# Two hybrid attention and mixture-of-experts layers with RMS-normalized output

A Trainium2 kernel in Tile, and a series of changes to it. Each change is traced through the code, then its result is given.

The residual stream for 256 rows stays in SBUF as `xr`, two row blocks of 128 partitions by 1024 columns, and `build` runs phases A to F over it. Projections split operands into a high and a low part, accumulate three matmuls per step in PSUM banks, and hand each bank to an `evac` function, which reads it with vector or scalar instructions. RMS statistics are gathered by halves: `half_squares(h)` sums squares of 512 columns into a four-column `ss` tile kept in `sums`, and `mean_squares` joins the halves before `power` raises the mean to -0.5 on GpSimd. Tiles of a tag share a fixed number of slots, and Tile derives the waits between engines from the recorded reads and writes of each tile. The end of phase E multiplies the first 512 columns by the final gain; phase F applies the row statistic to both halves and the gain to the second, and stores `out` in four pieces.

## The inputs

The reference program's inputs, by name, type and shape:

~~~text
x: float32 [1, 256, 1024]
mem: float32 [1, 256, 1024]
norm_g: float32 [2, 1024]
final_g: float32 [1024]
mem_norm_g: float32 [1024]
rel_bias: float32 [32, 12]
ev_w_in: float32 [1, 1024, 5120]
ev_pool_w: float32 [1, 4, 192, 192]
ev_pool_scale: float32 [1, 768]
ev_w_mem_kv: float32 [1, 1024, 1024]
ev_w_out: float32 [1, 2048, 1024]
od_w_in: float32 [1, 1024, 5668]
od_cmp_pe: float32 [1, 2, 32, 128]
od_cmp_w1: float32 [1, 2, 4096, 256]
od_cmp_b1: float32 [1, 2, 256]
od_cmp_w2: float32 [1, 2, 256, 128]
od_w_mem_kv: float32 [1, 1024, 1024]
od_w_out: float32 [1, 2048, 1024]
p_2: float32 [2, 1, 256, 256]
norm_mix_2: float32 [2, 1024]
w_in_2: float32 [2, 1024, 4256]
na_rpb_2: float32 [2, 8, 15, 31]
mla_q_norm_2: float32 [2, 384]
mla_wq_up_2: float32 [2, 384, 768]
mla_kv_norm_2: float32 [2, 256]
mla_wkv_up_2: float32 [2, 256, 1024]
w_na_o_2: float32 [2, 512, 1024]
w_mla_o_2: float32 [2, 512, 1024]
w_out_2: float32 [2, 1024, 1024]
norm_moe_2: float32 [2, 1024]
w_router_2: float32 [2, 1024, 16]
moe_w1_2: float32 [2, 16, 1024, 1024]
moe_w3_2: float32 [2, 16, 1024, 1024]
moe_w2_2: float32 [2, 16, 1024, 1024]
norm_ple_2: float32 [2, 1024]
ple_gate_w_2: float32 [2, 1024, 1024]
ple_w_2: float32 [2, 256, 1024]
norm_final_2: float32 [1024]
~~~

## The kernel

This version passes the check below. Parts that the changes do not touch are left out, as marked.

~~~python
import math
from contextlib import ExitStack, nullcontext
import numpy as np
import concourse.bass as bass
import concourse.tile as tile
from concourse import mybir
F32 = mybir.dt.float32
FR = mybir.dt.float32r
BF = mybir.dt.bfloat16
AF = mybir.ActivationFunctionType
OP = mybir.AluOpType
AX = mybir.AxisListType
P = 128
S = 256
D = 1024
EPS = 1e-6
BIGM = 1e30
NS = 19
def fr(ap):
    return ap.bitcast(FR)
def shape_constants():
    f = np.float32
# ... lines 23 to 68 left out
    def __init__(self, tiles):
        self.tiles = tiles
    def __getitem__(self, at):
        return self.tiles[at[1]][at[0], at[2]]
# ... lines 73 to 93 left out
GAINS = [
# ... lines 95 to 99 left out
GOFF = {key: sum(n for _, _, n in GAINS[:i]) for i, (key, _, _) in enumerate(GAINS)}
NCP = 481 + sum(n for _, _, n in GAINS)
def packed(given):
    given["rpb_rev"] = np.ascontiguousarray(given["na_rpb_2"].reshape(1, -1)[:, ::-1])
    cols = [np.asarray(given[name]).reshape(n, P).T for _, name, n in GAINS]
    return np.ascontiguousarray(np.concatenate([given["c_pack"]] + cols, 1))
def build(tc, A, out, phases="ABCDEF", taps=None, log=None, order=None, plan=None):
    nc = tc.nc
    V, AC, G, T, SY = nc.vector, nc.scalar, nc.gpsimd, nc.tensor, nc.sync
    with ExitStack() as ctx:
        slots = ctx.enter_context(tc.tile_pool(name="slots", bufs=NS))
        cp = ctx.enter_context(tc.tile_pool(name="cp", bufs=1))
        hp = ctx.enter_context(tc.tile_pool(name="hp", bufs=3))
        wp = ctx.enter_context(tc.tile_pool(name="wp", bufs=1))
        pp = ctx.enter_context(tc.tile_pool(name="pp", bufs=1, space=bass.MemoryType.PSUM))
        dp = ctx.enter_context(tc.tile_pool(name="dp", bufs=1, space=bass.MemoryType.DRAM))
        uid = [0]
        def nm(s):
            uid[0] += 1
            return f"{s}_{uid[0]}"
        def bank(name="b", tag="d"):
            bufs = {"d": 3, "s": 2, "t": 2, "o": 1}[tag]
            return pp.tile([P, 512], F32, tag=tag, bufs=bufs, name=nm(name))
        def small(n, name="s"):
            for size, bufs in ((8, 24), (32, 8), (64, 3), (128, 3), (256, 3)):
                if n <= size:
                    return wp.tile([P, size], F32, tag=f"sm{size}", bufs=bufs, name=nm(name))[:, 0:n]
        def w2(name, tag):
            return wp.tile([P, 512], F32, tag=tag, bufs={"p": 2, "pt": 2, "g": 2}[tag], name=nm(name))
# ... lines 129 to 132 left out
        def s8(name):
            live[0] += 1
            assert log is not None or live[0] <= NS, (name, live[0])
            if name[:2] != "w_":
                event(1, 0)
            return slots.tile([P, 2048], F32, tag="s8", name=nm(name))
        def free(n=1):
            live[0] -= n
            event(-n, 0)
# ... lines 142 to 148 left out
        def add_load(key, src, kc, n):
            assert kc * n <= 2048
            specs[key] = (src, kc, n)
# ... lines 152 to 158 left out
        def load_beside(key):
            src, kc, n = specs[key]
            beside[key] = []
            for k, tag in zip(range(kc), ("wh", "wl")):
                t = hp.tile([P, 1024], F32, tag=tag, name=nm("w_" + key))[:, :n]
                SY.dma_start(t, src[:, k, :])
                beside[key].append(t)
# ... lines 166 to 173 left out
        def done(key):
            if key in beside:
                return
            del ring[key]
            live[0] -= 1
            event(0, 1)
        def rows(ap, r0, n, c0, w):
            return ap[r0 : r0 + n, c0 : c0 + w].rearrange("(k p) n -> p k n", p=P)
        def load_b(key, W, c0, n, kc=8):
            for i in range(n // 256):
                add_load(f"{key}.{i}", rows(W, 0, kc * P, c0 + 256 * i, 256), kc, 256)
        def load_a(key, W, c0, n, kc=8, step=4):
            for i in range(0, kc, step):
                add_load(f"{key}.{i // step}", rows(W, i * P, step * P, c0, n), step, n)
        xr = cp.tile([P, 2, D], F32, name="xr")
        for tt in range(2):
            SY.dma_start(xr[:, tt, :], A["x"][0, tt * P : tt * P + P, :])
        cpk = cp.tile([P, NCP], F32, name="cpk")
# ... lines 192 to 198 left out
        mhalf = cp.tile([P, 16], F32, name="mhalf")
        G.memset(mhalf, -0.5)
        junk = cp.tile([P, 256], F32, name="junk")
        rows_r = cp.tile([P, 256], F32, name="rows_r")
# ... lines 203 to 205 left out
        def gc(key, i):
            o = GOFF[key] + i
            return gcol[:, o : o + 1]
        def rstd_of(ss, n, width):
            m = small(n, "ms")
            V.tensor_scalar(m, ss, 1.0 / width, EPS, op0=OP.mult, op1=OP.add)
            r = small(n, "rstd")
            G.tensor_tensor(r, m, mhalf[:, 0:n], op=OP.pow)
            return r
# ... lines 215 to 224 left out
        sums = {}
        def half_squares(h, src=None, key="x"):
            if h == 0:
                sums[key] = small(4, "ss")
            for tt in range(2):
                x_ = xr[:, tt, 512 * h : 512 * h + 512] if src is None else src[tt]
                AC.activation(junk.bitcast(BF), x_, AF.Square, accum_out=sums[key][:, 2 * h + tt : 2 * h + tt + 1])
            if h == 0:
                V.tensor_scalar(sums[key][:, 0:2], sums[key][:, 0:2], 1.0 / D, EPS, op0=OP.mult, op1=OP.add)
        def mean_squares(key="x"):
            ss = sums.pop(key)
            m = small(2, "ms")
            V.scalar_tensor_tensor(m, ss[:, 2:4], 1.0 / D, ss[:, 0:2], op0=OP.mult, op1=OP.add)
            return m
        def power(m):
            r = small(2, "rstd")
            sums["pow"] = G.tensor_tensor(r, m, mhalf[:, 0:2], op=OP.pow).ins
            return r
        def rstd_x():
            if "x" not in sums:
                half_squares(0)
                half_squares(1)
            return power(mean_squares())
# ... lines 248 to 274 left out
        def ch(t, nk=8):
            return t[:, 0 : nk * 256].rearrange("p (k t) -> p k t", t=256)
        def back(ap, start, step, n):
            return bass.AP(ap.tensor, ap.offset + start, [list(ap.ap[0]), [-step, n]])
        def flat2(ap):
            return ap.rearrange("p m t -> p (m t)")
# ... lines 281 to 283 left out
            def prep(k0):
                if k0 in (0, 2):
                    sl = slice(0, 256) if k0 == 0 else slice(256, 1024)
                    AC.activation(xn[0][:, sl], src2[0][:, sl], AF.Copy, scale=r[:, 0:1])
                    V.tensor_scalar(xn[1][:, sl], src2[1][:, sl], r[:, 1:2], None, op0=OP.mult)
            return xn, prep
        class Raw:
            def __init__(self, gkey, gi, name):
                self.uh, self.ul = ch(s8(name + "h")), ch(s8(name + "l"))
                self.gain = lambda k: gc(gkey, gi * 8 + k)
                self.u = ([self.uh], [self.ul])
            def half(self, h, src2=None):
                src2 = [xr[:, 0, :], xr[:, 1, :]] if src2 is None else src2
                sl = slice(4 * h, 4 * h + 4)
                return transposed_split(
                    [t[:, 512 * h : 512 * h + 512] for t in src2],
                    4,
                    lambda k: self.gain(4 * h + k),
                    self.uh[:, sl, :],
                    self.ul[:, sl, :],
                )
# ... lines 305 to 315 left out
        def split(src):
            a, b = src.shape[1], src.shape[2]
            h, l = (
                hp.tile([P, 1024], F32, tag=t, name=nm(t))[:, : a * b].rearrange("p (a b) -> p a b", a=a)
                for t in ("wh", "wl")
            )
            with behind(0):
                AC.activation(fr(h), src, AF.Copy)
            with behind(1):
                V.tensor_tensor(fr(l), src, h, op=OP.subtract)
            return fr(h), fr(l)
        marks = [[], []]
        def behind(engine):
            m = marks[engine]
            return tc.issue_after(m.pop(0)) if m else nullcontext()
        def uc(u, k):
            return fr(u[0][k // 8][:, k % 8, :]), fr(u[1][k // 8][:, k % 8, :])
# ... lines 333 to 353 left out
        def mm_a_acc(banks, w, n, u, ku, first, last):
            kc = w.shape[1]
            step = 2 if n > 256 else 4
            for k0 in range(0, kc, step):
                ks = min(step, kc - k0)
                h, l = split(w[:, k0 : k0 + ks, :])
                for tt in range(2):
                    o = banks[tt][:, :n]
                    sl = slice(tt * 128, tt * 128 + 128)
                    for j in range(ks):
                        a_h, a_l = uc(u, ku + k0 + j)
                        st, sp = first and k0 + j == 0, last and k0 + j == kc - 1
                        T.matmul(o, a_h[:, sl], h[:, j, :], start=st, stop=False)
                        T.matmul(o, a_h[:, sl], l[:, j, :], start=False, stop=False)
                        T.matmul(o, a_l[:, sl], h[:, j, :], start=False, stop=sp)
        def proj_a(keys, u, evac, kus=None, tag="d"):
            banks = [bank("ma", tag), bank("ma", tag)]
            ku = 0
            for i, key in enumerate(keys):
                w = get(key)
                n = w.shape[2]
                mm_a_acc(banks, w, n, u, ku if kus is None else kus[i], i == 0, i == len(keys) - 1)
                ku += w.shape[1]
                done(key)
            for tt in range(2):
                evac(tt, banks[tt][:, :n])
        def parts(key, n):
            return [f"{key}.{i}" for i in range(n)]
        def copy_b(dst, off=0, scale=None, eng="act"):
            def ev(ct, ps, m):
                d = dst[:, off + ct : off + ct + m, :]
                if eng == "act":
                    AC.activation(d, ps, AF.Copy, scale=1.0 if scale is None else scale)
                elif scale is None:
                    V.tensor_copy(d, ps)
                else:
                    V.tensor_scalar(d, ps, scale, None, op0=OP.mult)
            return ev
        def copy_a(dst, eng="dve", r=None):
            def ev(tt, ps):
                if eng == "act":
                    AC.activation(dst(tt), ps, AF.Copy, scale=1.0 if r is None else r[:, tt : tt + 1])
                elif r is None:
                    V.tensor_copy(dst(tt), ps)
                else:
                    V.tensor_scalar(dst(tt), ps, r[:, tt : tt + 1], None, op0=OP.mult)
            return ev
        def softmax_rows(sc, p, nb=None):
            mn, sm, rc = small(1, "mn"), small(1, "sum"), small(1, "rc")
            if nb is None:
                V.tensor_reduce(mn, sc, axis=AX.X, op=OP.min)
                AC.activation(p, sc, AF.Exp, bias=mn, scale=-1.0, accum_out=sm)
            else:
                V.tensor_tensor_reduce(p, sc, nb, 1.0, 3e38, OP.add, OP.min, mn)
                AC.activation(p, p, AF.Exp, bias=mn, scale=-1.0, accum_out=sm)
            V.reciprocal(rc, sm)
            V.tensor_scalar(p, p, rc, None, op0=OP.mult)
            return p
        def pT_of(ptiles, eng="act"):
# ... lines 413 to 421 left out
            if eng == "act":
                AC.activation(r, b, AF.Copy)
            else:
                V.tensor_copy(r, b)
            return r.rearrange("p (s t) -> p s t", s=2)
        def out_proj(key, u, korder, after):
            for h in range(2):
                def ev(tt, ps, h=h):
                    xs = xr[:, tt, h * 512 : (h + 1) * 512]
                    V.tensor_tensor(xs, ps, xs, op=OP.add)
                proj_a([f"{key}{h}.{g}" for g in korder], u, ev, [4 * g for g in korder])
                after(h)
        def load_out(key, W, korder):
            for h in range(2):
                for g in korder:
                    add_load(f"{key}{h}.{g}", rows(W, 512 * g, 512, 512 * h, 512), 4, 512)
        class Gated:
            def __init__(self, name):
                self.raw = [ch(s8(name + "r0")), ch(s8(name + "r1"))]
                self.sg = [ch(s8(name + "g0")), ch(s8(name + "g1"))]
                self.name = name
                self.yh, self.yl = [None, None], [None, None]
            def outputs(self, half):
                self.yh[half] = ch(s8(f"{self.name}h{half}"))
                self.yl[half] = ch(s8(f"{self.name}l{half}"))
            def r(self, c, n=1):
                return self.raw[c // 8][:, c % 8 : c % 8 + n, :]
            def g(self, c, n=1):
                return self.sg[c // 8][:, c % 8 : c % 8 + n, :]
            def gate(self, key, c):
                def ev(ct, ps, m):
                    th = w2("th", "g").rearrange("p (m t) -> p m t", m=2)
                    AC.activation(th, ps, AF.Tanh, scale=0.5)
                    V.scalar_tensor_tensor(self.g(c, 2), th, 1.0, ps, op0=OP.add, op1=OP.mult)
                proj_b([key], self.u, ev)
            def finish(self, c):
                r, g = flat2(self.r(c, 2)), flat2(self.g(c, 2))
                V.scalar_tensor_tensor(g, r, 0.5, g, op0=OP.mult, op1=OP.mult)
                h, l = (flat2(t[c // 8][:, c % 8 : c % 8 + 2, :]) for t in (self.yh, self.yl))
                AC.activation(fr(h), g, AF.Copy)
                G.tensor_tensor(fr(l), g, h, op=OP.subtract)
            def y(self):
                return (self.yh, self.yl)
        def mem_scores(h, xqT, mkT):
            b = bank("ms", "s")
            for tt in range(2):
                sc = b[:, 256 * tt : 256 * tt + 256]
                T.matmul(sc, xqT[:, h, tt * 128 : tt * 128 + 128], mkT[:, h, :], start=True, stop=True)
            return [softmax_rows(b[:, 256 * tt : 256 * tt + 256], small(256, "p")) for tt in range(2)]
        def mem_values(h, ps, mv, Y):
            pt = pT_of(ps)
            o = bank("mo", "o")
            for mt in range(2):
                T.matmul(o[:, :256], mv[:, mt, h * 128 : h * 128 + 128], pt[:, mt, :], start=(mt == 0), stop=(mt == 1))
            V.tensor_copy(flat2(Y.r(12 + h)), o[:, :256])
        class Ahead:
            def __init__(self):
                self.values = None
            def __call__(self, scores=None, values=None):
                ps = None if scores is None else scores()
                if self.values is not None:
                    self.values()
                self.values = None if values is None else lambda: values(ps)
        def tap(name):
            if taps is not None and name in taps:
                SY.dma_start(taps[name], xr)
        EG = [8, 10, 12, 14, 6, 4, 0, 2]
        EK = [2, 3, 1, 0]
        OG = [12, 14, 0, 2, 4, 6, 8, 10]
        OK = [3, 0, 1, 2]
        def loads_A():
            W = A["ev_w_in"][0]
# ... lines 494 to 509 left out
            W = A["od_w_in"][0]
# ... lines 511 to 527 left out
        def loads_mix(i):
            W = A["w_in_2"][i]
# ... lines 530 to 569 left out
        def phase_A():
            u = norm_T([xr[:, 0, :], xr[:, 1, :]], "norm_g", 0, "uT", lead=([0, 3, 7], [0, 3, 7]))
            rqk = s8("rqk")
            qT = rqk[:, 0:1024].rearrange("p (h t) -> p h t", h=4)
            kT = rqk[:, 1024:2048].rearrange("p (h t) -> p h t", h=4)
            rv = s8("rv")[:, 0:1536].rearrange("p (a n) -> p a n", a=2)
            def rot_evac(dst, scale):
                def ev(ct, ps, m):
                    rot = get("ret_tab")[:, 0, 0:512].rearrange("p (a t) -> p a t", a=2)
                    for i in range(m):
                        src = ps[:, i, :]
                        d = dst[:, ct + i, :]
                        t1 = w2("r1", "p")
                        for a, b in ((0, 64), (64, 0)):
                            V.tensor_tensor(
                                t1[a : a + 64, 256:512], src[b : b + 64, :], rot[a : a + 64, 1, :], op=OP.mult
                            )
                        V.tensor_tensor(t1[:, 0:256], src, rot[:, 0, :], op=OP.mult)
                        G.tensor_tensor(d, t1[:, 0:256], t1[:, 256:512], op=OP.add)
                        if scale is not None:
                            G.tensor_scalar(d, d, scale, None, op0=OP.mult)
                return ev
            proj_b(parts("rq", 2), u, rot_evac(qT, 128.0 ** -0.5))
# ... lines 593 to 600 left out
            def za_evac(ct, ps, m):
                AC.activation(zp[:, ct : ct + m, 16:272], ps, AF.Copy)
            proj_b(parts("za", 3), u, za_evac)
            pieces = {
# ... lines 605 to 639 left out
            def mem_kv():
                t = s8("memkv")
                return t[:, 0:1024].rearrange("p (h t) -> p h t", h=4), t[:, 1024:2048].rearrange("p (m n) -> p m n", m=2)
            def mem_k(l, mk, part):
                proj_b([f"mk{l}.{part}"], mu, copy_b(mk, 2 * part))
            def mem_v(l, mv):
                proj_a(parts(f"mv{l}", 2), mu, copy_a(lambda tt: mv[:, tt, :]))
            Y = Gated("ye")
            Y.u = u
            rt = s8("ro")[:, 0:1536].rearrange("p (a n) -> p a n", a=2)
            def retention(h):
# ... lines 651 to 667 left out
                V.tensor_scalar(ve, mvr[:, 1:4:2], EPS, None, op0=OP.add)
                G.tensor_tensor(rs, ve, mhalf[:, 0:2], op=OP.pow)
                for tt in range(2):
                    last = V.tensor_scalar(
# ... lines 672 to 679 left out
            def exq(part):
                proj_b([f"exq.{part}"], u, copy_b(xq, 2 * part, scale=-(128.0 ** -0.5)))
            def pool_products():
                pw = get("pool_w")
                for half in range(2):
# ... lines 685 to 701 left out
                    for j in range(3):
                        AC.activation(flat2(Y.r(c0 + j)), bk[j][:, 0:256], AF.Copy, scale=gc("pool_scale", c0 + j))
                done("pool_w")
                free()
# ... lines 706 to 741 left out
            G.memset(fs[0:12, 0:128], BIGM)
            AC.activation(fs[0:12, 127:383], fb[0:12, 0:256], AF.Copy, scale=-1.0)
            fd = dp.tile([12, 384], F32, name="fd")
            G.dma_start(fd[:, 0:383], fs[0:12, 0:383])
# ... lines 746 to 759 left out
            free(6)
            out_proj("eo", Y.y(), EK, half_squares)
            free(4)
            tap("h1")
            u = norm_T([xr[:, 0, :], xr[:, 1, :]], "norm_g", 1, "uT1", rstd_x())
            mk1, mv1 = mem_kv()
            mem_k(1, mk1, 0)
# ... lines 767 to 773 left out
            KK = kvt[:, 0:1024].rearrange("p (v b t) -> p v b t", v=2, b=2)
            VV = kvt[:, 1024:2048].rearrange("p (a b n) -> p a b n", a=2, b=2)
# ... lines 776 to 785 left out
            def kcv_evac(ct, ps, m):
                AC.activation(kcv[:, ct // 2, :, :], ps, AF.Copy)
            proj_b(parts("kcv", 2), u, kcv_evac)
            def kk_evac(b_):
                def ev(ct, ps, m):
                    V.tensor_copy(KK[:, :, b_, :], ps)
                return ev
            kcmp = small(32, "kcmp")
            vcmp = vcm.rearrange("p (v n) -> p v n", v=2)
            for a in range(2):
# ... lines 796 to 826 left out
                th = small(64, "hx")
                AC.activation(th, hx, AF.Tanh, scale=0.5)
                V.scalar_tensor_tensor(th, th, 1.0, hx, op0=OP.add, op1=OP.mult)
                hT = small(64, "hT")
# ... lines 831 to 874 left out
            for tt in range(2):
                AC.activation(glg[:, tt, :], gbt[:, 36 * tt : 36 * tt + 36], AF.Tanh, scale=0.5)
                V.tensor_scalar(glg[:, tt, :], glg[:, tt, :], 1.0, 0.5, op0=OP.add, op1=OP.mult)
            V.tensor_scalar(glg[:, 0, 0:12], glg[:, 0, 0:12], rowm, None, op0=OP.mult)
            Y = Gated("yo")
            Y.u = u
            og = list(OG)
            def gates(n):
                for _ in range(n):
                    c = og.pop(0)
                    Y.gate(f"og{c}.0", c)
            qa = [ch(s8("nsaq0")), ch(s8("nsaq1"))]
            proj_b(parts("oxq", 2), u, copy_b(qa[1], 4, scale=-(128.0 ** -0.5)))
            ahead = Ahead()
            def mem_head(h):
                ahead(lambda: mem_scores(h, qa[1][:, 4:8, :], mk1), lambda ps: mem_values(h, ps, mv1, Y))
            pcT = s8("pcT")[:, 0:1024].rearrange("p (g i a t) -> p g i a t", g=2, i=2, a=2)
            pcs = s8("pcs")
            def cmp_probs(g):
# ... lines 894 to 909 left out
                V.tensor_tensor(v, v, mn.unsqueeze(3).to_broadcast([P, 2, 6, 16]), op=OP.subtract)
                AC.activation(v, v, AF.Exp, scale=-1.0)
                V.tensor_reduce(sm, v, axis=AX.X, op=OP.add)
                V.reciprocal(sm, sm)
# ... lines 914 to 916 left out
                for i in range(2):
                    for tt in range(2):
# ... lines 919 to 922 left out
                        )
                AC.activation(pcT[:, g, :, :, :].rearrange("p i a t -> p (i a t)"), pb, AF.Copy)
            def nsa_head(h):
                g, hh = h // 6, h % 6
# ... lines 927 to 935 left out
                for tt in (1, 0):
# ... lines 937 to 947 left out
                    for j, (d, s_, b_) in enumerate(cols):
                        AC.activation(d, d, AF.Exp, bias=mn[:, j : j + 1], scale=-1.0, accum_out=sm[:, j : j + 1])
                    V.reciprocal(rcp, sm)
                    V.tensor_tensor(rcp, rcp, glg[:, tt, h + 12 : h + 25 : 12], op=OP.mult)
# ... lines 952 to 957 left out
                    pt = w2("npt", "pt")
                    AC.activation(pt[:, 0 : 2 * n], pb[:, 0 : 2 * n], AF.Copy)
                    for j in range(nb):
                        br, st = (j // 2, j % 2) if tt else (j, 0)
                        T.matmul(
# ... lines 963 to 965 left out
                            start=False,
                            stop=(tt == 0 and j == nb - 1),
                        )
                V.tensor_copy(flat2(Y.r(h)), o[:, 0:256])
            def oq(q):
                proj_b([f"oq.{q}"], u, copy_b(qa[q // 4], (2 * q) % 8, scale=-(128.0 ** -0.5)))
            for q in range(3):
                oq(q)
# ... lines 974 to 1007 left out
            free(6)
            gbc = gain_rows(A["final_g"])
            yt = s8("x1g").rearrange("p (a d) -> p a d", a=2)
            raw = Raw("norm_mix", 0, "uTm")
            def after(h):
                sl = slice(512 * h, 512 * h + 512)
                half_squares(h)
                for tt in range(2):
                    V.tensor_tensor(yt[:, tt, sl], xr[:, tt, sl], gbc[:, sl], op=OP.mult)
                raw.half(h, [yt[:, 0, :], yt[:, 1, :]])
                half_squares(h, [yt[:, 0, sl], yt[:, 1, sl]], "y")
            out_proj("oo", Y.y(), OK, after)
            free(4)
            tap("h2")
            m = mean_squares()
            my = small(2, "my")
            ssy = sums.pop("y")
            V.scalar_tensor_tensor(my, ssy[:, 2:4], 1.0 / D, ssy[:, 0:2], op0=OP.mult, op1=OP.add)
            V.tensor_scalar(my, my, EPS, None, op0=OP.subtract)
# ... lines 1027 to 1029 left out
            for tt in range(2):
                G.tensor_scalar(xr[:, tt, :], yt[:, tt, :], r1[:, tt : tt + 1], None, op0=OP.mult)
            free(2)
            tap("x1")
        def gain_rows(g_ap):
            gbc = s8("gbc")[:, 0:1024]
            G.dma_start(gbc, g_ap.partition_broadcast(P))
            return gbc
        def phase_mix(i):
            if i in mixes:
                raw_u, r = mixes.pop(i)
            else:
                raw_u, r = Raw("norm_mix", i, "uTm"), None
                for h in range(2):
                    raw_u.half(h)
                    half_squares(h)
            if r is None:
                r = rstd_x()
            u = raw_u.u
            rb = small(256, "rb").rearrange("p (a m) -> p a m", a=2)
            G.tensor_copy(rb, r.unsqueeze(2).to_broadcast([P, 2, 128]))
            b = bank("R", "s")
            for tt in range(2):
                T.matmul(b[:, 128 * tt : 128 * tt + 128], rb[:, tt, :], ident, start=True, stop=True)
            AC.activation(rows_r, b[:, 0:256], AF.Copy)
            R = rows_r.unsqueeze(1)
            raw = s8("naE")[:, 0:1752].rearrange("p (h x) -> p h x", h=8)
# ... lines 1057 to 1061 left out
            E = [s8("naE2")[:, 0:1536].rearrange("p (h e c) -> p h e c", h=4, e=6) for _ in range(2)]
# ... lines 1063 to 1066 left out
            def kvl_evac(tt, ps):
                V.tensor_scalar(lat[tt][:, 384:640], ps[:, 0:256], r[:, tt : tt + 1], None, op0=OP.mult)
                V.tensor_scalar(kr[:, tt, :], ps[:, 256:288], r[:, tt : tt + 1], None, op0=OP.mult)
            proj_a(parts(f"kvl{i}", 2), u, kvl_evac)
            ssl = small(4, "ssl")
            for tt in range(2):
                junk = w2("sql", "g")
                for j, (a, b, f_) in enumerate(((0, 384, 256.0 / 384.0), (384, 640, 1.0))):
                    V.tensor_tensor_reduce(
                        junk[:, 0 : b - a], lat[tt][:, a:b], lat[tt][:, a:b], f_, 0.0, OP.mult, OP.add,
                        ssl[:, 2 * tt + j : 2 * tt + j + 1],
                    )
# ... lines 1079 to 1092 left out
            def nq_evac(ct, ps, m):
                V.scalar_tensor_tensor(
                    nq[:, ct : ct + m, :], ps, -0.125, R.to_broadcast([P, m, 256]), op0=OP.mult, op1=OP.mult
                )
            def nk_evac(ct, ps, m):
                V.tensor_tensor(nk[:, ct : ct + m, :], ps, R.to_broadcast([P, m, 256]), op=OP.mult)
# ... lines 1099 to 1111 left out
            def put_pair(u_, c, ps):
                AC.activation(fr(u_[0][0][:, c, :]), ps, AF.Copy)
                V.tensor_tensor(fr(u_[1][0][:, c, :]), ps, u_[0][0][:, c, :], op=OP.subtract)
            def attend(heads, scores, value, u_, depth=1):
# ... lines 1116 to 1135 left out
            def probabilities(q, k, nb=None):
# ... lines 1137 to 1140 left out
                return [
                    softmax_rows(b[:, 256 * tt : 256 * tt + 256], p[:, 256 * tt : 256 * tt + 256], nb and nb(tt))
                    for tt in range(2)
                ]
            def na_scores(h):
                c, p0 = h // 2, 64 * (h % 2)
                def nb(tt):
                    e0 = 2 if tt == 0 else 0
                    return E[h // 4][:, h % 4, e0 : e0 + 4, :].rearrange("p e c -> p (e c)")
# ... lines 1150 to 1152 left out
            def na_value(st, h):
                return nv[:, st, h * 64 : h * 64 + 64]
# ... lines 1155 to 1158 left out
            for hf in range(2):
                def q_evac(tt, ps, hf=hf):
                    d = mq[:, tt, 4 * hf : 4 * hf + 4, :].rearrange("p h d -> p (h d)")
                    AC.activation(d, ps, AF.Copy, scale=-(96.0 ** -0.5))
                proj_a([f"qu{i}.{hf}"], lu, q_evac, [0])
            for hf in range(2):
                def kv_evac(tt, ps, hf=hf):
                    pv = ps.rearrange("p (h d) -> p h d", h=4)
                    AC.activation(mk[:, tt, 4 * hf : 4 * hf + 4, 0:64], pv[:, :, 0:64], AF.Copy)
                    V.tensor_copy(mv[:, tt, 4 * hf : 4 * hf + 4, :], pv[:, :, 64:128])
                proj_a([f"kvu{i}.{hf}"], lu, kv_evac, [3])
            free(2)
            for tt in range(2):
# ... lines 1172 to 1184 left out
                q2 = qr[:, 256:512].rearrange("p (h d) -> p h d", h=8)
                x_ = mq[:, tt, :, 64:96]
                G.tensor_tensor(q1, x_, cos.unsqueeze(1).to_broadcast([P, 8, 32]), op=OP.mult)
                xv = x_.rearrange("p h (a b f) -> p h a b f", a=2, b=2)
                qv = q2.rearrange("p h (a b f) -> p h a b f", a=2, b=2)
                for b_ in range(2):
# ... lines 1191 to 1195 left out
                    )
                G.tensor_tensor(x_, q1, q2, op=OP.add)
            attend(range(4, 8), na_scores, na_value, na_u)
            free(4)
            mqT, mkT = ch(s8("mlaqT")), ch(s8("mlakT"))
            def mla_scores(h):
                b = bank("mqk", "t")
                for a_, src in ((0, mq), (1, mk)):
                    for tt in range(2):
                        T.transpose(b[0:96, a_ * 256 + tt * 128 : a_ * 256 + tt * 128 + 128], src[:, tt, h, :], ident)
                AC.activation(mqT[0:96, h, :], b[0:96, 0:256], AF.Copy)
                V.tensor_copy(mkT[0:96, h, :], b[0:96, 256:512])
                return probabilities(lambda tt: mqT[0:96, h, tt * 128 : tt * 128 + 128], mkT[0:96, h, :])
# ... lines 1209 to 1212 left out
            for key, dst in ((f"ga{i}", tga), (f"gb{i}", tgb)):
                def g_evac(ct, ps, m, dst=dst):
                    d = dst[:, ct : ct + m, :]
                    V.tensor_tensor(d, ps, R.to_broadcast([P, m, 256]), op=OP.mult)
                    AC.activation(d, d, AF.Tanh, scale=0.5)
                for q in range(4):
                    proj_b([f"{key}.{q}"], u, lambda ct, ps, m, q=q, dst=dst: g_evac(2 * q + ct, ps, m, dst))
            free(2)
            mh, ml = ch(s8("mgh")), ch(s8("mgl"))
            def a_evac(ct, ps, m):
                V.scalar_tensor_tensor(mA[:, ct : ct + m, :], tga[:, ct : ct + m, :], 1.0, ps, op0=OP.add, op1=OP.mult)
            proj_b(parts(f"na{i}", 2), na_u, a_evac)
            def b_evac(ct, ps, m):
# ... lines 1226 to 1231 left out
                h_ = flat2(mh[:, ct : ct + m, :])
                AC.activation(fr(h_), d, AF.Copy, scale=0.5)
                V.scalar_tensor_tensor(fr(flat2(ml[:, ct : ct + m, :])), d, 0.5, h_, op0=OP.mult, op1=OP.subtract)
            proj_b(parts(f"ml{i}", 2), ml_u, b_evac)
# ... lines 1236 to 1240 left out
            routers[i] = route
        routers, mixes, final = {}, {}, {}
        class Router:
            def __init__(self, i):
# ... lines 1245 to 1259 left out
                self.pT = w2("pT", "pt")
                AC.activation(self.pT, b, AF.Copy)
                self.pe = None
                self.parts = [(h, tt, k) for h in range(2) for tt in range(2) for k in range(2)]
            def ple(self, n):
                if self.pe is None:
                    self.pe = s8("pe").rearrange("p (a d) -> p a d", a=2)
                for h, tt, k in self.parts[:n]:
# ... lines 1268 to 1272 left out
                    if k == 1:
                        AC.activation(self.pe[:, tt, h * 512 : h * 512 + 512], self.bank, AF.Copy)
                        if tt == 1:
                            done(key)
                del self.parts[:n]
            def half(self, h):
                for k0 in range(4 * h, 4 * h + 4, 2):
                    b = bank("xT", "t")
                    for tt in range(2):
                        for q in range(2):
                            t = T.transpose(
                                b[:, q * 256 + tt * 128 : q * 256 + tt * 128 + 128],
                                xr[:, tt, (k0 + q) * 128 : (k0 + q + 1) * 128],
                                ident,
                            )
                    if k0 == 6:
                        with tc.issue_after(t.ins):
                            self.ple(1)
                    d = self.xT[:, k0 : k0 + 2, :].rearrange("p k t -> p (k t)")
                    if k0 % 4 == 0:
                        AC.activation(d, b, AF.Copy)
                    else:
                        V.tensor_copy(d, b)
                    for tt in range(2):
                        for k in (k0, k0 + 1):
                            self.last = T.matmul(
                                self.lg[tt][:, 0:16],
                                self.xT[:, k, tt * 128 : tt * 128 + 128],
                                self.wr[:, k, :],
                                start=(k == 0),
                                stop=(k == 7),
                            )
                half_squares(h)
            def choose(self):
                r = rstd_x()
                mx, nb, sm = small(2, "mx"), small(2, "nb"), small(2, "afs")
                for tt in range(2):
# ... lines 1310 to 1312 left out
                for tt in range(2):
                    AC.activation(
# ... lines 1315 to 1317 left out
                        bias=nb[:, tt : tt + 1],
                        scale=r[:, tt : tt + 1],
                        accum_out=sm[:, tt : tt + 1],
                    )
                free()
# ... lines 1323 to 1358 left out
        def phase_moe(i):
# ... lines 1360 to 1364 left out
            r, af, place, pe = route.choose()
            def gather(xg, e0, n):
                oh = small(256, "ohr").rearrange("p (a e j) -> p a e j", a=2, e=4)
                pl = place.rearrange("p (a e) -> p a e", a=2)[:, :, e0 : e0 + n].unsqueeze(3).to_broadcast([P, 2, n, 32])
# ... lines 1369 to 1372 left out
                for kb in range(2):
                    b = bank("xg", "t")
                    for q in range(4):
                        k = kb * 4 + q
                        for tt in range(2):
                            T.matmul(
                                b[:, q * w : q * w + w],
                                xr[:, tt, k * 128 : k * 128 + 128],
                                oh[:, tt, 0:n, :].rearrange("p e j -> p (e j)"),
                                start=(tt == 0),
                                stop=(tt == 1),
                            )
                    V.tensor_tensor(
                        xg[kb][:, :, 32 * (e0 % 4) : 32 * (e0 % 4) + w],
                        b[:, 0 : 4 * w].rearrange("p (k n) -> p k n", k=4),
                        gcol[:, o + 4 * kb : o + 4 * kb + 4].unsqueeze(2).to_broadcast([P, 4, w]),
                        op=OP.mult,
                    )
            def xg_tiles():
                return [w2("xg", "g").rearrange("p (k n) -> p k n", k=4) for _ in range(2)]
            acc = [[bank("acc"), bank("acc")], [bank("acc"), bank("acc", "o")]]
            xg = xg_tiles()
            gather(xg, 0, 4)
            for e in range(16):
                e4 = e % 4
                hb = bank("hb", "s")
                for q in range(4):
                    ka, kb_ = f"x{i}.{e}.a{q}", f"x{i}.{e}.b{q}"
                    wa, wb = get(ka), get(kb_)
                    for kk in range(2):
                        k = q * 2 + kk
                        for j in range(4):
                            w = (wa, wb)[j // 2]
                            T.matmul(
                                hb[32 * j : 32 * j + 32, :],
                                xg[k // 4][:, k % 4, 32 * e4 : 32 * e4 + 32],
                                w[:, kk, (j % 2) * 512 : (j % 2) * 512 + 512],
                                start=(k == 0),
# ... lines 1411 to 1415 left out
                hsb = w2("hsb", "p")
                AC.activation(hsb, hb, AF.Copy)
                tb = bank("hT", "t")
                for c in range(4):
                    T.transpose(tb[:, c * 128 : c * 128 + 128], hsb[:, c * 128 : c * 128 + 128], ident)
                tv = tb.rearrange("p (c n) -> p c n", c=4)
                th = small(256, "th").rearrange("p (c n) -> p c n", c=4)
                AC.activation(th, tv[:, :, 0:64], AF.Tanh, scale=0.5)
                V.scalar_tensor_tensor(th, th, 1.0, tv[:, :, 0:64], op0=OP.add, op1=OP.mult)
                hT = small(256, "hTs").rearrange("p (c n) -> p c n", c=4)
# ... lines 1426 to 1443 left out
                V.tensor_copy(oT, ob[:, 0:256])
                if e4 == 3 and e < 15:
                    xg = xg_tiles()
                    gather(xg, e + 1, 4)
                if e == 15:
                    break
# ... lines 1450 to 1464 left out
                            )
                    done(kc_)
                ys = w2("ys", "pt")
                V.tensor_copy(ys, yb)
                for nh in range(2):
                    for tt in range(2):
                        p0 = 64 * nh
                        T.matmul(
                            acc[tt][nh],
                            oT[p0 : p0 + 64, tt * 128 : tt * 128 + 128],
                            ys[p0 : p0 + 64, :],
                            start=(e == 0),
                            stop=False,
                        )
            raw = Raw("norm_ple", i, "uTp")
            for nh in range(2):
                yb = bank("yb", "s")
                for q in range(2):
                    kc_ = f"x{i}.15.c{2 * nh + q}"
                    w = get(kc_)
                    for kk in range(4):
                        T.matmul(
                            yb[32 * kk : 32 * kk + 32, :],
                            hT[:, kk, 32 * q : 32 * q + 32],
                            w[:, kk, :],
                            start=(q == 0),
                            stop=(q == 1),
                            tile_position=(0, 32 * kk),
                        )
                    done(kc_)
                ys = w2("ys", "pt")
                V.tensor_copy(ys, yb)
                for tt in range(2):
                    T.matmul(acc[tt][nh], oT[:, tt * 128 : tt * 128 + 128], ys, start=False, stop=True)
                for tt in range(2):
                    xs = xr[:, tt, nh * 512 : (nh + 1) * 512]
                    V.tensor_tensor(xs, acc[tt][nh], xs, op=OP.add)
                his, los = raw.half(nh)
                if nh == 0:
                    marks[0][:] = his[3:]
                half_squares(nh)
            tap(f"xmoe{i}")
            u = raw.u
            rh = small(2, "rh")
            V.tensor_scalar(rh, rstd_x(), 0.5, None, op0=OP.mult)
            for h in range(2):
                def ev(tt, ps, h=h):
                    tg = w2("tg", "g")
                    AC.activation(tg, ps, AF.Tanh, scale=rh[:, tt : tt + 1])
                    V.scalar_tensor_tensor(tg, tg, 1.0, pe[:, tt, h * 512 : h * 512 + 512], op0=OP.add, op1=OP.mult)
                    xs = xr[:, tt, h * 512 : h * 512 + 512]
                    V.scalar_tensor_tensor(xs, tg, 0.5, xs, op0=OP.mult, op1=OP.add)
                if h == 0 and i == 0:
                    raw = Raw("norm_mix", 1, "uTm")
                if h == 0 and i == 1:
                    with tc.issue_after(sums["pow"]):
                        final["gain"] = gain_rows(A["norm_final_2"])
                    final["xg"] = s8("xg").rearrange("p (a d) -> p a d", a=2)[:, :, 0:512]
                proj_a(parts(f"pg{i}{h}", 2), u, ev)
                if i == 0:
                    raw.half(h)
                half_squares(h)
                if h == 0 and i == 1:
                    for tt in range(2):
                        V.tensor_tensor(final["xg"][:, tt, :], xr[:, tt, 0:512], final["gain"][:, 0:512], op=OP.mult)
            free(3)
            if i == 0:
                mixes[1] = (raw, None)
            tap(f"xple{i}")
        for ph in phases:
            if ph == "A":
                phase_A()
            elif ph in "BD":
                phase_mix("BD".index(ph))
            elif ph in "CE":
                phase_moe("CE".index(ph))
            elif ph == "F":
                r = rstd_x()
                gbc = final["gain"]
                for tt in range(2):
                    o = final["xg"][:, tt, :]
                    AC.activation(o, o, AF.Copy, scale=r[:, tt : tt + 1])
                    x_ = xr[:, tt, 512:1024]
                    V.scalar_tensor_tensor(x_, x_, r[:, tt : tt + 1], gbc[:, 512:1024], op0=OP.mult, op1=OP.mult)
                    SY.dma_start(out[0, tt * 128 : tt * 128 + 128, 0:512], o)
                    SY.dma_start(out[0, tt * 128 : tt * 128 + 128, 512:1024], x_)
                free(2)
_INS = [
    "x", "mem", "norm_g", "final_g", "mem_norm_g", "rel_bias", "ev_w_in", "ev_pool_w", "ev_pool_scale",
    "ev_w_mem_kv", "ev_w_out", "od_w_in", "od_cmp_pe", "od_cmp_w1", "od_cmp_b1", "od_cmp_w2", "od_w_mem_kv",
    "od_w_out", "p_2", "norm_mix_2", "w_in_2", "na_rpb_2", "mla_q_norm_2", "mla_wq_up_2", "mla_kv_norm_2",
    "mla_wkv_up_2", "w_na_o_2", "w_mla_o_2", "w_out_2", "norm_moe_2", "w_router_2", "moe_w1_2", "moe_w3_2",
    "moe_w2_2", "norm_ple_2", "ple_gate_w_2", "ple_w_2", "norm_final_2",
]
def kernel(**inputs):
    import concourse.bacc as bacc
    from concourse.bass_utils import run_bass_kernel_spmd
    given = {n: np.ascontiguousarray(inputs[n]) for n in _INS}
    given.update(shape_constants())
    given["c_pack"] = packed(given)
    def declare(nc):
        A = {
            name: nc.dram_tensor(f"in_{name}", a.shape, mybir.dt.from_np(a.dtype), kind="ExternalInput").ap()
            for name, a in given.items()
        }
        return A, nc.dram_tensor("out_0", (1, S, D), F32, kind="ExternalOutput").ap()
    def fresh():
        return bacc.Bacc("TRN2", target_bir_lowering=False, num_devices=1)
    plan = planned(fresh, declare)
    nc = fresh()
    A, out = declare(nc)
    with tile.TileContext(nc, schedule_with_timeline_sim=True) as tc:
        build(tc, A, out, plan=plan)
    r = run_bass_kernel_spmd(nc, [{f"in_{name}": a for name, a in given.items()}], core_ids=[0])
    return r.results[0]["out_0"]
~~~

## The check

Each version is built for the chip and then run in the instruction-level simulator with its race detector on. The run must end, and the outputs must be finite and agree with the reference within bounds. A version can fail by a data race (a PSUM bank conflict among them), a semaphore race, a deadlock, NaN or inf, wrong values, a read of memory that it has not written, or a refusal by the build. The simulator fills memory that was never written with NaN and refuses most reads of bytes that still belong to an earlier tile. Tile gives a tile its slot at its first write; tiles of one tag take their slots in the order in which the code first writes them, while other ready work may be reordered; a deadlock over slots is found when the kernel is built.

## Change 1, to the kernel above

~~~diff
--- before.py
+++ after.py
@@ -1507,6 +1507,18 @@
             u = raw.u
             rh = small(2, "rh")
             V.tensor_scalar(rh, rstd_x(), 0.5, None, op0=OP.mult)
+            def last_rows(tt):
+                ss = sums["x"]
+                x_ = xr[:, tt, 512:1024]
+                AC.activation(junk.bitcast(BF), x_, AF.Square, accum_out=ss[:, 2 + tt : 3 + tt])
+                m, rr = small(1, "ms"), small(1, "rstd")
+                V.scalar_tensor_tensor(m, ss[:, 2 + tt : 3 + tt], 1.0 / D, ss[:, tt : tt + 1], op0=OP.mult, op1=OP.add)
+                G.tensor_tensor(rr, m, mhalf[:, 0:1], op=OP.pow)
+                o = final["xg"][:, tt, :]
+                AC.activation(o, o, AF.Copy, scale=rr)
+                V.scalar_tensor_tensor(x_, x_, rr, final["gain"][:, 512:1024], op0=OP.mult, op1=OP.mult)
+                SY.dma_start(out[0, tt * 128 : tt * 128 + 128, 0:512], o)
+                SY.dma_start(out[0, tt * 128 : tt * 128 + 128, 512:1024], x_)
             for h in range(2):
                 def ev(tt, ps, h=h):
                     tg = w2("tg", "g")
@@ -1514,6 +1526,8 @@
                     V.scalar_tensor_tensor(tg, tg, 1.0, pe[:, tt, h * 512 : h * 512 + 512], op0=OP.add, op1=OP.mult)
                     xs = xr[:, tt, h * 512 : h * 512 + 512]
                     V.scalar_tensor_tensor(xs, tg, 0.5, xs, op0=OP.mult, op1=OP.add)
+                    if h == 1 and i == 1:
+                        last_rows(tt)
                 if h == 0 and i == 0:
                     raw = Raw("norm_mix", 1, "uTm")
                 if h == 0 and i == 1:
@@ -1523,7 +1537,8 @@
                 proj_a(parts(f"pg{i}{h}", 2), u, ev)
                 if i == 0:
                     raw.half(h)
-                half_squares(h)
+                if h == 0 or i == 0:
+                    half_squares(h)
                 if h == 0 and i == 1:
                     for tt in range(2):
                         V.tensor_tensor(final["xg"][:, tt, :], xr[:, tt, 0:512], final["gain"][:, 0:512], op=OP.mult)
@@ -1539,15 +1554,6 @@
             elif ph in "CE":
                 phase_moe("CE".index(ph))
             elif ph == "F":
-                r = rstd_x()
-                gbc = final["gain"]
-                for tt in range(2):
-                    o = final["xg"][:, tt, :]
-                    AC.activation(o, o, AF.Copy, scale=r[:, tt : tt + 1])
-                    x_ = xr[:, tt, 512:1024]
-                    V.scalar_tensor_tensor(x_, x_, r[:, tt : tt + 1], gbc[:, 512:1024], op0=OP.mult, op1=OP.mult)
-                    SY.dma_start(out[0, tt * 128 : tt * 128 + 128, 0:512], o)
-                    SY.dma_start(out[0, tt * 128 : tt * 128 + 128, 512:1024], x_)
                 free(2)
 _INS = [
     "x", "mem", "norm_g", "final_g", "mem_norm_g", "rel_bias", "ev_w_in", "ev_pool_w", "ev_pool_scale",
~~~

The final RMS normalization and the four stores to `out` move from phase F into a per-row-block function `last_rows`, called from `ev` when `h == 1 and i == 1`, and the last `half_squares(1)` is skipped. Two things are to be checked: whether `sums["x"]` holds the first half's scaled squares when `last_rows` reads it, and whether `final["xg"]` is written with the gained first half before `last_rows` scales it.

After the `h == 0` call of `proj_a`, the test `h == 0 or i == 0` holds, so `half_squares(0)` binds a fresh `small(4, "ss")` to `sums["x"]`. It writes columns 0 and 1 and turns each into its sum over 1024 plus `EPS`. `last_rows` runs from `evac(tt, banks[tt][:, :n])` of the second `proj_a`, with no `sums.pop` in between. Its `Square` reads `xr[:, tt, 512:1024]` after `ev` has updated those bytes and writes column `2 + tt`. Then `m` is that column over 1024 plus column `tt`, the full mean with `EPS` once, and `pow` with -0.5 gives the row scale.

`final["xg"]` and `final["gain"]` are filled while `h == 0`; the product for both `tt` comes from `xr[:, tt, 0:512]`, already final. The in-place `Copy` is traced later on the same tile, so Tile makes it wait. Scaling row block 0 of `xr` leaves block 1 alone, and `proj_a` reads `u`, not `xr`. Four stores of 128 by 512 cover all 262144 elements once, each after its scaling.

Verdict: it passes the check.

Result: the version passed the check.

## Change 2, to the kernel above

~~~diff
--- before.py
+++ after.py
@@ -1523,7 +1523,8 @@
                 proj_a(parts(f"pg{i}{h}", 2), u, ev)
                 if i == 0:
                     raw.half(h)
-                half_squares(h)
+                if h == 0 or i == 0:
+                    half_squares(h)
                 if h == 0 and i == 1:
                     for tt in range(2):
                         V.tensor_tensor(final["xg"][:, tt, :], xr[:, tt, 0:512], final["gain"][:, 0:512], op=OP.mult)
~~~

The call `half_squares(h)` in the gate loop of `phase_moe` is now made only when `h == 0 or i == 0`, while phase F stays as it was. Two things are to be checked: whether phase F's `rstd_x` obtains sums that cover both halves of the final `xr`, and whether columns 2 and 3 of `sums["x"]` are written before `mean_squares` reads them.

For `i == 1` the gate loop calls `half_squares(0)` after its first half, which binds a fresh `small(4, "ss")` to `sums["x"]` and writes columns 0 and 1. At `h == 1` both parts of the test are false, so nothing is emitted. Phase F calls `rstd_x()`, whose `if "x" not in sums` finds the key present and skips its own two calls. The sums it obtains therefore cover only columns 0 to 511 of `xr`.

Columns 2 and 3 of an `ss` tile are written only through `accum_out=sums[key][:, 2 * h + tt : 2 * h + tt + 1]` with `h` equal to 1. The call in the `nh` loop filled another tile, which `rstd_x()` popped for `rh`. `mean_squares` still reads `ss[:, 2:4]`. This tile sits in one of 24 `sm8` slots, which earlier tiles have used: each `mem_scores` or `mla_scores` call takes six. The two columns still belong to an earlier tile, so the simulator refuses the read. Without that refusal, an earlier tile's values would stand in for the sums of the second half.

Verdict: it reads memory that it has not written, or goes out of bounds.

Result: the version read memory that it had not written, or went out of bounds.

~~~text
RuntimeError: Attempt to read data for sbuf tensor ss_2590_13407 (id: 2031) accessed memory that's potentially conflicting with
  - ss_1701_9104 (line 126, 
~~~

## Change 3, on top of change 1

~~~diff
--- before.py
+++ after.py
@@ -1537,8 +1537,7 @@
                 proj_a(parts(f"pg{i}{h}", 2), u, ev)
                 if i == 0:
                     raw.half(h)
-                if h == 0 or i == 0:
-                    half_squares(h)
+                half_squares(h)
                 if h == 0 and i == 1:
                     for tt in range(2):
                         V.tensor_tensor(final["xg"][:, tt, :], xr[:, tt, 0:512], final["gain"][:, 0:512], op=OP.mult)
~~~

The condition around `half_squares(h)` in the gate loop is removed, so it also runs for `h == 1, i == 1`, after both `last_rows` calls. Two things are to be checked: whether each `last_rows` reads its column of `sums["x"]` before `half_squares(1)` rewrites it, and whether the values that `half_squares(1)` takes from the already scaled `xr` stay out of `out`.

In the second `proj_a`, `ev` runs for `tt` 0 and 1, and each calls `last_rows(tt)`: `Square` writes column `2 + tt` of `sums["x"]`, and `V.scalar_tensor_tensor(m, ss[:, 2 + tt : 3 + tt], ...` reads it. `half_squares(1)` is traced only after `proj_a` has returned, so both reads stand before its two writes to columns 2 and 3. It takes no new tile, since `small(4, "ss")` belongs to its `h == 0` branch. Tile records the read and the later write of the same columns and makes the scalar engine wait, so each `m` is formed from the column that its own `last_rows` wrote.

The added `Square` instructions read `xr[:, tt, 512:1024]` after the in-place scaling by `rr` and the gain. They only read `xr`, as the stores to `out` do, so the stored bytes are unchanged. Their elementwise output goes to `junk`, a scratch tile, and their sums go to columns 2 and 3. Phase F is only `free(2)` and calls no `rstd_x`, so nothing reads those sums afterwards. The row scales and the four stores stay as they were built.

Verdict: it passes the check.

Result: the version passed the check.
